# A change to a kernel

A Trainium2 kernel in raw Bass. Each change is traced through the code before it is run; then its result is given, and at the end why.

## The inputs

From the reference program:

~~~python
D_MODEL = 2048
BATCH = 1
SEQ = 512
DEPTH = 1
ATTN_HEADS = 8
ATTN_QK_DIM = 64
ATTN_V_DIM = 2 * ATTN_QK_DIM
ATTN_QK_WIDTH = ATTN_HEADS * 2 * ATTN_QK_DIM
ATTN_WIDTH = ATTN_HEADS * ATTN_V_DIM
Q_BLOCK = 128
MLSTM_HEADS = 4
MLSTM_QK_DIM = 128
MLSTM_V_DIM = 256
MLSTM_QK_WIDTH = MLSTM_HEADS * MLSTM_QK_DIM
MLSTM_WIDTH = MLSTM_HEADS * MLSTM_V_DIM
CONV_WIDTH = 4
CHUNK = 64
N_MEM = 256
CROSS_HEADS = 4
CROSS_HEAD_DIM = 128
CROSS_WIDTH = CROSS_HEADS * CROSS_HEAD_DIM
D_FF = 4 * D_MODEL
EPS = 1e-6
IN_WIDTHS = (ATTN_QK_WIDTH, ATTN_QK_WIDTH, ATTN_WIDTH, 2 * MLSTM_QK_WIDTH, MLSTM_WIDTH, MLSTM_WIDTH, MLSTM_HEADS, MLSTM_HEADS, D_MODEL, D_MODEL)
IN_WIDTH = sum(IN_WIDTHS)
kernel_name = "hybrid_diffattn_mlstm_gated_block"
_drawn_inputs = setup_inputs
def setup_inputs(seed: int = 0) -> dict:
    key = jax.random.key(seed)
    ks = iter(jax.random.split(key, 40))
    f32 = jnp.float32
    def normal(shape, scale):
        return jax.random.normal(next(ks), shape, f32) * scale
    def gain(shape):
        return 1.0 + normal(shape, 0.02)
    L = DEPTH
    return {
        "x": normal((BATCH, SEQ, D_MODEL), 1.0),
        "mem": normal((BATCH, N_MEM, D_MODEL), 1.0),
        "norm_mix": gain((L, D_MODEL)),
        "w_in": normal((L, D_MODEL, IN_WIDTH), D_MODEL ** -0.5),
        "b_igate": normal((L, MLSTM_HEADS), 0.1),
        "b_fgate": jnp.broadcast_to(jnp.linspace(3.0, 6.0, MLSTM_HEADS, dtype=f32), (L, MLSTM_HEADS)) + normal((L, MLSTM_HEADS), 0.1),
        "conv_w": normal((L, CONV_WIDTH, 2 * MLSTM_QK_WIDTH), CONV_WIDTH ** -0.5),
        "conv_b": normal((L, 2 * MLSTM_QK_WIDTH), 0.02),
        "lam_q1": normal((L, ATTN_QK_DIM), 0.1),
        "lam_k1": normal((L, ATTN_QK_DIM), 0.1),
        "lam_q2": normal((L, ATTN_QK_DIM), 0.1),
        "lam_k2": normal((L, ATTN_QK_DIM), 0.1),
        "attn_norm": gain((L, ATTN_V_DIM)),
        "mlstm_norm": gain((L, MLSTM_WIDTH)),
        "w_attn_br": normal((L, ATTN_WIDTH, D_MODEL), ATTN_WIDTH ** -0.5),
        "w_mlstm_br": normal((L, MLSTM_WIDTH, D_MODEL), MLSTM_WIDTH ** -0.5),
        "w_out": normal((L, D_MODEL, D_MODEL), D_MODEL ** -0.5),
        "norm_cross": gain((L, D_MODEL)),
        "norm_mem": gain((L, D_MODEL)),
        "w_cq": normal((L, D_MODEL, CROSS_WIDTH), D_MODEL ** -0.5),
        "w_ckv": normal((L, D_MODEL, 2 * CROSS_WIDTH), D_MODEL ** -0.5),
        "w_co": normal((L, CROSS_WIDTH, D_MODEL), CROSS_WIDTH ** -0.5),
        "norm_mlp": gain((L, D_MODEL)),
        "w_up": normal((L, D_MODEL, D_FF), D_MODEL ** -0.5),
        "w_down": normal((L, D_FF, D_MODEL), D_FF ** -0.5),
        "norm_final": gain((D_MODEL,)),
    }
def setup_inputs(seed=0):
    import zlib
    import numpy as np
    out = dict(_drawn_inputs(seed))
    spreads = {}
    factors = {'norm_mix': 3.127,
     'b_igate': 64.0,
     'conv_b': 8.0,
     'lam_k1': 8.0,
     'lam_q2': 8.0,
     'attn_norm': 7.312,
     'mlstm_norm': 8.0,
     'norm_cross': 8.0,
     'norm_mem': 8.0,
     'norm_mlp': 9.848,
     'norm_final': 7.45}
    for name, (base, spread) in spreads.items():
        noise = np.random.default_rng([zlib.crc32(name.encode()), seed]).standard_normal(out[name].shape)
        drawn = base * np.exp(spread * noise) if base else spread * noise
        out[name] = __import__('jax').numpy.asarray(drawn.astype(out[name].dtype))
    for name, factor in factors.items():
        out[name] = (out[name] * factor).astype(out[name].dtype)
    return out
~~~

## The kernel

This version passes the check below. Parts that the changes do not touch are left out, as marked.

~~~python
import math
from contextlib import ExitStack
import numpy as np
import concourse.bass as bass
from concourse import mybir
F32 = mybir.dt.float32
F32R = mybir.dt.float32r
ACT = mybir.ActivationFunctionType
ALU = mybir.AluOpType
AX = mybir.AxisListType.X
P = 128
SEQ = 512
D = 2048
NT = SEQ // P
KD = D // P
# ... lines 16 to 26 left out
BLK = 512
# ... lines 28 to 35 left out
B_ABR, B_MBR, B_OUT, B_CQ, B_CO, B_FF = 18, 22, 26, 30, 31, 35
# ... lines 37 to 39 left out
UP_FRESH = ("P1", "P2", "P7")
UNITS = 14
RING = 4
N_UP = 16
N_BLOCKS = 32
OPERANDS = ("P1", "P4", "P2", "P5", "P6", "P7", "P3")
OPERANDS_Q7 = ("P1", "P4", "P2", "P5", "C12", "P6", "P7", "P3")
OPERAND_POS = {"P1": 4, "P4": 4, "P2": 5, "P5": 8, "C12": 9, "P6": 10, "P7": 11, "P3": 12}
SUM_POS = {"S1": 6, "S2": 7, "S3": 10, "S4": 11}
# ... lines 49 to 54 stand in the diff
SUM_STORES = (2, 4, 2)
SUM_LOADS = ((5, 5), (3, 0))
class Wide_no:
    def __init__(self, i, loads):
        self.turn, self.first, self.rows, self.opens, self.loaded = 0, i, i % 2, i % 2 == 0, 16 * (loads + i % 2 + 1)
    def units(self, i):
        return UNITS * self.first + i
# ... lines 62 to 67 left out
class Block_no:
    def __init__(self, turn, per, first):
        self.turn, self.per, self.first = turn, per, first
    def of(self, n, i=0):
        return self.turn * (self.per * n) + (self.first * n + i)
# ... lines 73 to 75 left out
    def units(self, i):
        return self.of(UNITS, UNITS * N_WIDE + i)
# ... lines 78 to 81 left out
    def loads(self):
        return self.of(16, 512 + 16)
    def next(self, by=1):
        return Block_no(self.turn, self.per, self.first + by)
def operand_list(b):
    return OPERANDS_Q7 if isinstance(b.turn, int) and b.of(1) >= N_UP - 2 else OPERANDS
def operands_before(b, name):
    extra = 1 if isinstance(b.turn, int) and b.of(1) == N_UP - 1 else 0
# ... lines 90 to 95 stand in the diff
def stage_before(b, name):
    i = operand_list(b).index(name)
    per = (3, 2, 2)[i % STAGES]
    extra = 1 if isinstance(b.turn, int) and b.of(1) == N_UP - 1 and i % STAGES == 1 else 0
    return b.of(per, extra + i // STAGES)
def uses_before(blk, m):
    return blk - (1 if m >= 2 and blk >= 2 else 0)
# ... lines 103 to 106 left out
        self.eng, self.sem, self.n, self.turn = eng, sem, 0, 0
# ... lines 108 to 111 left out
def hybrid_layer(nc, x, mem, norm_mix, w_in, b_igate, b_fgate, conv_w, conv_b, lam_q1, lam_k1, lam_q2, lam_k2,
# ... lines 113 to 115 left out
    KB = 1024
    NG = NT * MH
    def at(name, offset, shape, dt=F32):
        return nc.alloc_sbuf_tensor_at(name, shape, dt, offset=int(offset))
# ... lines 120 to 159 left out
    RAW = cursor[0]
# ... lines 161 to 164 left out
    A = RAW + 64 * KB
# ... lines 166 to 193 left out
    S = R2 + 32 * KB + 256
# ... lines 195 to 218 left out
    cqT = at("cqT", S + 2 * KB, [P, CH, SEQ])
    probT = [at("probT0", S + 10 * KB, [P, SEQ]), at("probT1", R + 24 * KB, [P, SEQ])]
    fhi = [at(f"fhi{s}", RAW + (32 + 4 * s) * KB, [P, 2 * BLK], F32R) for s in range(RING)]
    flo = [at(f"flo{s}", RAW + (48 + 4 * s) * KB, [P, 2 * BLK], F32R) for s in range(RING)]
    flat = [at(f"flat{s}", RAW + s * 8 * KB, [P, 4 * BLK]) for s in range(4)]
    assert mix_end - mix_start >= 4 * KB
    mix = [at("mix0", mix_start, [P, 2 * BLK]), at("mix1", S + 18 * KB, [P, 2 * BLK])]
# ... lines 226 to 237 stand in the diff
    c11 = (c11_0, c11_1)
    operand_tile = {"P4": c22, "P2": c21, "C12": c12, "P5": s1, "P6": s2, "P7": c12, "P3": c21}
    x_half = [at("x_half0", S + 2 * KB, [P, 2, D]), at("x_half1", R + 16 * KB, [P, 2, D])]
    SIDE_AT = ({"P1": A, "P2": A + 8 * KB, "P6": A + 32 * KB, "P7": A + 40 * KB, "P5": R, "P4": R + 8 * KB, "P3": A + 16 * KB},
               {"P1": A + 24 * KB, "P2": A + 48 * KB, "P6": A + 56 * KB, "P7": R2, "P5": R2 + 8 * KB, "P4": R2 + 16 * KB,
                "P3": R2 + 24 * KB})
    sides = [{n: at(f"side_{n}_{i}", SIDE_AT[i][n], [P, 2, 4, 256], F32R) for n in PRODUCTS} for i in range(2)]
    side_c12 = at("side_c12", A + 32 * KB, [P, 2, 4, 256], F32R)
    gain_f = at("gain_f", A, [P, D])
    junk_l = [at(f"junk_l{m}", A + (8 + 4 * m) * KB, [P, D // 2]) for m in range(NT)]
    junk_r = [at(f"junk_r{i}", (A + (40 + 2 * i) * KB) if i < 4 else R + 2 * (i - 4) * KB, [P, BLK]) for i in range(2 * NT)]
    sum_place = [at(f"sum_place{i}", (R, R + 8 * KB, R2 + 16 * KB, R + 16 * KB)[i], [P, 2, 4, 256], F32R) for i in range(4)]
    sum_f = [at(f"sum_f{i}", (R, R + 8 * KB, R2 + 16 * KB)[i] + 4 * KB, [P, 4, 256]) for i in range(3)]
    wide_mix = [[at(f"wide_mix{i}_{u}", (R2, R)[i] + (24 + 4 * u) * KB, [P, 2 * BLK]) for u in range(2)] for i in range(2)]
    CK = S + 14 * KB
# ... lines 253 to 260 stand in the diff
    hid_dram = nc.dram_tensor("hid_scratch", [8, 8, P, 2, 2, BLK], F32).ap()
    sem = nc.alloc_semaphore
    vec_loaded, if_loaded, fin_loaded = (
        sem(n) for n in ("vec_loaded", "if_loaded", "fin_loaded"))
    mo_loaded = sem("mo_loaded")
    x_again = [sem(f"x_again{j}") for j in range(4)]
# ... lines 267 to 275 left out
    bank_free = [sem(f"bank_free{m}") for m in range(4)]
# ... lines 277 to 302 left out
    x2_sq, x2T_full, x2T_hi, x3_sq, f_stat, f_rs_ok = (
        sem(n) for n in ("x2_sq", "x2T_full", "x2T_hi", "x3_sq", "f_stat", "f_rs_ok"))
    x_part = sem("x_part")
# ... lines 306 to 309 left out
    unit_hi, unit_lo, unit_used, act_read, dve_read, hid_ready, sum_ready, side_hi, side_lo, mix_w_ready, pair_free = (
        sem(n) for n in ("unit_hi", "unit_lo", "unit_used", "act_read", "dve_read", "hid_ready", "sum_ready", "side_hi",
                         "side_lo", "mix_w_ready", "pair_free"))
    def wait_bank(eng, blk, m, n_last, turn=0, per=4, last_bank=3):
# ... lines 314 to 317 left out
    def freed(blk, m, turn=0):
        return turn + (uses_before(blk, m) + 1)
    def score_bank(h, half):
        return (acc if h % 2 else aux)[half]
    def x_parts(name):
        return X_PARTS.index(name) + 1
    def bank_pair(s, name):
        i = PRODUCTS.index(name) % 2
# ... lines 326 to 333 stand in the diff
        return part.rearrange("p (k n) -> p k n", k=2 if down else 4)
    def piece_of(slot, half, down):
        n = BLK if down else 256
        return tiles(flat[slot][:], down)[:, :, n * half:n * (half + 1)]
    def operand_source(b, name):
        return c11[b.first % 2] if name == "P1" else operand_tile[name]
    UP_SLOT = {"P1": (0, 0), "P2": (1, 0), "P7": (0, 0), "P5": (0, 1), "P4": (1, 1)}
    DOWN_SLOT = {"P1": (0, 0), "P2": (1, 0), "P7": (0, 1), "P5": (0, 0), "P4": (1, 0), "P3": (1, 1)}
# ... lines 342 to 378 left out
    def cols(k, n=P):
        return slice(k * n, (k + 1) * n)
# ... lines 381 to 383 left out
    def _(sp):
        def load(n, slot, src, turn=0, per=0):
# ... lines 386 to 410 left out
        def load_wide(slot, b, first_column, ready, count):
            k = 8 * (slot // 2) + 4 * b.rows + 2 * (slot % 2)
            sp.wait_ge(ready, count)
            sp.dma_start(tiles(flat[slot][:], True), w_in_v[:, k:k + 2, first_column:first_column + 2 * BLK]).then_inc(raw_loaded[slot], 16)
        def load_sum(rows, name, p, used):
            sp.wait_ge(unit_used, used)
# ... lines 417 to 433 left out
        for g, lo in enumerate((9, 10, 13, 14)):
            sp.wait_ge(unit_lo, values_1.units(lo))
# ... lines 436 to 440 left out
        sp.dma_start(place_at(0), sums_at(0, "P6")).then_inc(place_loaded(0), 16)
        sp.dma_start(place_at(1), sums_at(0, "P7")).then_inc(place_loaded(1), 16)
# ... lines 443 to 445 left out
        sp.dma_start(place_at(3), sums_at(0, "P5")).then_inc(place_loaded(3), 16)
# ... lines 447 to 455 left out
        for g, lo in enumerate((9, 10, 13, 14)):
            sp.wait_ge(unit_lo, state_values_1.units(lo))
# ... lines 458 to 461 left out
        def gate_tile(k):
            if 2 <= k < KD + 2:
                sp.wait_ge(bank_free[(k - 2) % 4], freed(B_ABR + (k - 2) // 4, (k - 2) % 4))
            elif k >= KD + 2:
                sp.wait_ge(ys_ready, k - 1 - KD)
            sp.dma_start(gate_in[k % 2][:], gates_dram[k // 4, :, cols(k % 4, SEQ)]).then_inc(gate_loaded[k % 2], 16)
        def residual(j):
            sp.dma_start(xs[:, :, cols(j, BLK)], x_v[:, :, cols(j, BLK)]).then_inc(x_again[j], 16)
# ... lines 470 to 476 left out
        for j in range(1, 8):
# ... lines 478 to 480 left out
            if j == 6:
                sp.wait_ge(hm_lo, KD // 2)
# ... lines 483 to 507 left out
        def load_side(i, q, name, used=None):
            src = hid_dram[q, PRODUCTS.index(name)].rearrange("q p h a n -> p (q h a n)")
            if used is not None:
                sp.wait_ge(unit_used, used)
            sp.dma_start(sides[i][name][:].bitcast(F32).rearrange("p h k n -> p (h k n)"), src).then_inc(side_loaded[i][PRODUCTS.index(name) // 4], 16)
# ... lines 513 to 533 left out
        first = Block_no(0, 2, 0)
        for slot in range(4):
            load_up(slot, first, lo_ready, G_FF - 3 + slot)
            for j in {2: (0,), 3: (1, 2, 3)}.get(slot, ()):
                for m in range(4):
                    sp.wait_ge(bank_free[m], freed(B_CO + j, m))
                sp.dma_start(x2_dram[:, :, cols(j, BLK)], xs[:, :, cols(j, BLK)]).then_inc(x2_stored, 16)
# ... lines 541 to 639 left out
    def _(act):
        step = Steps(act, act_step)
        def split(n, turn=0, per=0):
# ... lines 643 to 665 left out
        def evac(blk, m, n_last, dst, src, turn=0, last_bank=3):
# ... lines 667 to 681 left out
        for first, count, src in ((V_MIX, 16, norm_mix), (V_MEM, 16, norm_mem), (V_CROSS, 16, norm_cross),
                                  (V_MLP, 16, norm_mlp), (V_CB, 8, conv_b), (V_ATT, 1, attn_norm), (V_ML, 8, mlstm_norm)):
# ... lines 684 to 711 left out
        def score_operands_hi(h, first=False):
# ... lines 713 to 761 left out
                    wide_copy(first, {5: "P1", 9: "P6", 11: "P7"}[n], tile)
# ... lines 763 to 765 left out
                    wide_copy(first, "P3", tile)
                unit_split_hi(second, n, True)
        wide_hi(values_0, values_1, 2, value_tile)
        act.wait_ge(unit_used, values_1.units(12))
        split(G_K)
        act.wait_ge(unit_used, values_1.units(UNITS))
        for j in range(2):
            for g in range(4):
                split(G_K + 4 * j + g + 1)
                if j and g == 0:
                    act.wait_ge(bank_free[0], freed(B_K, 0))
# ... lines 777 to 780 left out
        nc.scalar.activation(wif_parts[:, :, 0:2 * MH], wif_raw[:], ACT.Copy).then_inc(wif_hi_ok, 1)
        def gate_evac(blk, m, n_last, turn):
            wait_bank(act, blk, m, n_last, turn)
            nc.scalar.activation(gate_out[:, m, :], acc[m][:], ACT.Tanh, scale=0.5).then_inc(bank_free[m], 1)
        def gate_store(blk, turn, first):
            act.wait_ge(bank_free[3], freed(blk, 3, turn))
            act.dma_start(gates_dram[ds(turn + first, 1)].rearrange("a p n -> p (a n)"),
                          gate_out[:].rearrange("p k t -> p (k t)")).then_inc(gate_stored, 16)
        def attention_head(h, first=False, last=False):
            for g in range(NT):
                n, done = (g + 1) * P, h * NT + (g + 1)
                act.wait_ge(max_ready, done)
# ... lines 793 to 809 left out
                act.wait_ge(mixT_full, done)
                nc.scalar.activation(wmixT[:, 0:n], aux[2][:, 0:n], ACT.Copy).then_inc(mixT_ready, 1)
                if g == 3:
                    gate_evac(B_GATE, 1, G_GATE + 3, h)
                act.wait_ge(att_full, done)
# ... lines 815 to 819 left out
        attention_head(0, first=True)
# ... lines 821 to 827 left out
        nc.scalar.activation(ifT[:], aux[0][0:4 * MH, :], ACT.Copy).then_inc(ifT_ready, 1)
        wide_hi(state_values_0, state_values_1, RING, state_value_tile)
        act.wait_ge(unit_used, state_values_1.units(12))
        split(G_MQK)
        act.wait_ge(unit_used, state_values_1.units(UNITS))
        def silu_exponential(k):
            act.wait_ge(bank_free[k % 4], freed(B_MQK + k // 4, k % 4))
# ... lines 835 to 838 left out
        for j in range(2):
            for g in range(4):
# ... lines 841 to 845 left out
                if j == 0:
                    for k in (2 * g, 2 * g + 1):
                        nc.scalar.activation(br_hi[:, k, :], aqT[:, k, :], ACT.Copy).then_inc(att_hi, 1)
# ... lines 849 to 871 left out
        for m in range(4):
            nc.scalar.activation(moT[:, 4 + m, :], acc[m][:], ACT.Tanh, scale=0.5).then_inc(bank_free[m], 1)
# ... lines 874 to 884 left out
        def output_hi(k):
            act.wait_ge(hm_ready, 2 * (NG - MH + k // 2 + 1))
            nc.scalar.activation(br_hi[:, k, :], hmT[:, k, :], ACT.Copy).then_inc(hm_hi, 1)
# ... lines 888 to 902 left out
        for j in range(4):
            for g in range(2):
                split(G_MBR + 2 * j + g + 1)
            for k in range(4 * j, 4 * j + 4):
                act.wait_ge(ys_ready, k + 1)
                nc.scalar.activation(act_hi[:, k, :], ysum[k % 2][:], ACT.Copy).then_inc(y_hi, 1)
        def squares(blk, m, j, done, before, turn=0):
            act.wait_ge(bank_free[m], freed(blk, m, turn))
            if before is not None:
                act.wait_ge(done, before)
            nc.scalar.activation(junk[:], xs[:, m, cols(j, BLK)], ACT.Square, accum_out=x_sums[:, m, j:j + 1]).then_inc(done, 1)
# ... lines 914 to 942 left out
        for h in range(CH):
            act.wait_ge(cT_full, 2 * h + 1)
            nc.scalar.activation(probT[0][:], aux[2][:], ACT.Copy).then_inc(cT_act, 1)
# ... lines 946 to 950 left out
            nc.scalar.activation(coT_hi[:, h, :], acc[2 + h % 2][:], ACT.Copy).then_inc(co_hi, 1)
        def mlp_input(k):
            kk, bank = k % 8, aux[k % 4][:].rearrange("p (t n) -> p t n", t=2)
            act.wait_ge(x2T_full, k + 1)
            gain = vec[:, V_MLP + k:V_MLP + k + 1]
            if k < 8:
                nc.scalar.activation(b11_hi[:, kk, :], bank[:, 0], ACT.Identity, scale=gain)
                nc.scalar.activation(x_top[:, kk], bank, ACT.Identity, scale=gain).then_inc(x2T_hi, 1)
            else:
                nc.scalar.activation(x_low[:, :, 0, kk, :], bank, ACT.Identity, scale=gain)
                nc.scalar.activation(x_low_f[:, :, 1, kk, :], bank, ACT.Identity, scale=gain).then_inc(x2T_hi, 1)
        block0 = Block_no(0, 2, 0)
        for j in range(4):
# ... lines 964 to 974 left out
            squares(B_CO + j, 3, j, x2_sq, 4 * j + 3)
        act.wait_ge(granule_used, G_FF)
        unit_split_hi(block0, 2, False)
        unit_split_hi(block0, 3, False)
        for k in range(12, KD):
            mlp_input(k)
        act.wait_ge(x_part, x_parts("T2 b"))
        nc.scalar.activation(t2_hi[:], x_top[:, :, 0], ACT.Copy).then_inc(x2T_hi, 1)
# ... lines 983 to 1006 stand in the diff
            if name in ("P1", "P4", "P2", "C12"):
                act.wait_ge(hid_ready, b.of(8, 2 * ("P1", "P4", "P2", "C12").index(name) + 2))
            else:
                act.wait_ge(sum_ready, b.of(4, 8 + ("P5", "P6", "P7", "P3").index(name) + 1))
            st = stage(b, name)
            if not b.opens or operand_list(b).index(name) >= STAGES:
                act.wait_ge(stage_stored[st], 16 * SUM_STORES[st] + stage_before(b, name) * 16)
            nc.scalar.activation(staged[st][:, 0], operand_source(b, name)[:], ACT.Copy).then_inc(side_hi, 1)
        def store_operand(b, name):
            i = 7 if name == "C12" else PRODUCTS.index(name)
            dst = hid_dram[ds(b.turn * (b.per // 2) + b.first // 2, 1), i, :, :, b.first % 2, :].rearrange("q p h n -> p (q h) n")
            act.wait_ge(side_lo, operands_before(b, name) + 1)
            act.dma_start(dst, staged[stage(b, name)][:].bitcast(F32)).then_inc(stage_stored[stage(b, name)], 16)
        def operands_at(b, n):
            for name in operand_list(b):
                if OPERAND_POS[name] == n - 1:
                    store_operand(b, name)
            if n == 0:
# ... lines 1025 to 1030 stand in the diff
                    operand_hi(b, name)
        def up_block(b):
            first = isinstance(b.turn, int) and b.of(1) == 0
            for n in range(UNITS):
                if n in (5, 9, 11):
                    product_read(b, {5: "P1", 9: "P6", 11: "P7"}[n])
                if not first or n >= RING:
                    unit_split_hi(b, n, False)
                if first and n == 5:
                    nc.scalar.activation(t1_hi[:], t1_f[:], ACT.Copy).then_inc(x2T_hi, 1)
                if first and n == 6:
                    act.wait_ge(x_part, x_parts("P6 lo"))
                    nc.scalar.activation(x_top_r[:, :, 0], x_top[:, :, 1], ACT.Copy).then_inc(x2T_hi, 1)
# ... lines 1044 to 1067 left out
        for n in range(8):
            act.wait_ge(raw_loaded[2 * (n // 4) + n % 2], last.loads())
            act.wait_ge(unit_used, last.units(n - RING + 1))
            nc.scalar.activation(tiles(fhi[ring(last, n)][:], True), plain_source(n), ACT.Copy).then_inc(unit_hi, 1)
# ... lines 1072 to 1075 left out
        def left_scale(m):
# ... lines 1077 to 1079 left out
            nc.scalar.activation(left, left, ACT.Copy, scale=f_rs[:, m:m + 1]).then_inc(out_left, 1)
# ... lines 1081 to 1089 left out
    def _(dve):
        step = Steps(dve, dve_step)
        def split(n, turn=0, per=0):
# ... lines 1093 to 1116 left out
        def transposed_lo(k, hi_ok, bank, dst, hi, gain, done):
            dve.wait_ge(hi_ok, k + 1)
            nc.vector.scalar_tensor_tensor(out=dst, in0=bank, scalar=vec[:, gain + k:gain + k + 1], in1=hi.bitcast(F32),
                                           op0=ALU.mult, op1=ALU.subtract).then_inc(done, 1)
# ... lines 1121 to 1149 left out
        for m in range(4):
            wait_bank(dve, B_CKV, m, G_CKV + 3)
            nc.vector.tensor_tensor(ckT[:, m, :], acc[m][:, 0:MEM], rs_row[:], ALU.mult).then_inc(bank_free[m], 1)
# ... lines 1153 to 1162 left out
        nc.vector.tensor_scalar(lam_s[0:1, 1:2], lam_s[0:1, 0:1], -LAM_INIT, None, ALU.add).then_inc(lam_val, 1)
# ... lines 1164 to 1173 left out
        def x_sum(rows, name):
            f, f1, f2 = sum_f[SUM_PLACE[name]], sum_f[SUM_PLACE["P5"]], sum_f[SUM_PLACE["P6"]]
            done = 4 * (1 - rows) + SUM_ORDER.index(name)
            def hi(row, half):
                return x_quarter(act_hi, rows, row, half).bitcast(F32)
            def lo(row, half):
# ... lines 1180 to 1187 left out
            if done:
                dve.wait_ge(sum_ready, done)
# ... lines 1190 to 1193 left out
        def x_sum_lo(rows, name):
            p = SUM_PLACE[name]
            dve.wait_ge(side_hi, 4 * (1 - rows) + SUM_ORDER.index(name) + 1)
            nc.vector.tensor_tensor(sum_place[p][:, 1], sum_f[p][:], sum_place[p][:, 0].bitcast(F32), ALU.subtract).then_inc(side_lo, 1)
        def wide_land(b, name, tile):
            half, side_ = LAND[name]
            i = PRODUCTS.index(name)
            dve.wait_ge(unit_used, b.units(2 * i + 2))
# ... lines 1202 to 1206 left out
        dve.wait_ge(xT_hi_ok, KD)
        dve.wait_ge(xT_lo_ok, KD)
# ... lines 1209 to 1235 left out
                            wide_land(b, {7: "P2", 13: "P5"}[n], tile)
                    else:
                        if n == 1:
                            wide_land(first, "P4", tile)
# ... lines 1240 to 1245 left out
            wide_land(second, "P4", tile)
            split(next_granule)
            wide_land(second, "P3", tile)
# ... lines 1249 to 1270 left out
        def attention_head(h, last=False):
            step.turn = h * steps_per_head
            step(nc.vector.tensor_scalar(alibi[:], alibi[:], 0.5, None, ALU.mult))
            for g in range(NT):
                n, done = (g + 1) * P, h * NT + (g + 1)
# ... lines 1276 to 1391 left out
        def unit_first(u):
# ... lines 1393 to 1395 left out
            nc.vector.tensor_tensor(ew[:], aux[0][:, 0:P], above[:], ALU.add).then_inc(masked_ready, 1)
# ... lines 1397 to 1402 left out
        def unit_second(u):
# ... lines 1404 to 1418 left out
            elif u < NG - MH:
                nc.vector.scalar_tensor_tensor(out=state[:, h, :], in0=state[:, h, :], scalar=weight[:, 3, u:u + 1],
                                               in1=aux[3][:, 0:MV + 1], op0=ALU.mult, op1=ALU.add).then_inc(c_ready, 1)
# ... lines 1422 to 1433 left out
        def attention_part(j, m):
# ... lines 1435 to 1437 left out
            nc.vector.scalar_tensor_tensor(out=y1T[:, k, :], in0=gate_in[k % 2][:], scalar=1.0, in1=acc[m][:],
                                           op0=ALU.add, op1=ALU.mult).then_inc(bank_free[m], 1)
# ... lines 1440 to 1442 left out
        def output_gate(half):
# ... lines 1444 to 1446 left out
            else:
                dve.wait_ge(bank_free[3], freed(B_MO + 1, 3))
# ... lines 1449 to 1482 left out
        for j in range(4):
            for g in range(2):
                split(G_MBR + 2 * j + g + 1)
            for m in range(4):
                k = 4 * j + m
                dve.wait_ge(gate_loaded[k % 2], ((KD + k) // 2 + 1) * 16)
                wait_bank(dve, B_MBR + j, m, G_MBR + 2 * j + 1)
                nc.vector.scalar_tensor_tensor(out=ysum[k % 2][:], in0=gate_in[k % 2][:], scalar=1.0, in1=acc[m][:],
                                               op0=ALU.add, op1=ALU.mult).then_inc(bank_free[m], 1)
                dve.wait_ge(bank_free[m], freed(B_MBR + j, m))
                nc.vector.tensor_tensor(ysum[k % 2][:], ysum[k % 2][:], y1T[:, k, :], ALU.add).then_inc(ys_ready, 1)
# ... lines 1494 to 1498 left out
        for j in range(4):
# ... lines 1500 to 1504 left out
            for m in range(4):
# ... lines 1506 to 1510 left out
                nc.vector.scalar_tensor_tensor(out=xs[:, m, cols(j, BLK)], in0=acc[m][:], scalar=0.5,
                                               in1=xs[:, m, cols(j, BLK)], op0=ALU.mult, op1=ALU.add).then_inc(bank_free[m], 1)
# ... lines 1513 to 1539 left out
        def cross_output_lo(h):
            dve.wait_ge(co_hi, h + 1)
            nc.vector.tensor_tensor(coT_lo[:, h, :], acc[2 + h % 2][:], coT_hi[:, h, :].bitcast(F32), ALU.subtract).then_inc(co_lo, 1)
# ... lines 1543 to 1562 left out
        def top_inputs(g):
            k = slice(4 * g, 4 * g + 4)
            dve.wait_ge(x2T_hi, 4 * g + 4)
            nc.vector.tensor_tensor(b11_lo[:, k], x_top[:, k, 0], b11_hi[:, k].bitcast(F32), ALU.subtract).then_inc(x_part, 1)
            input_sum(g, "T1").then_inc(x_part, 1)
        def low_sums(g):
            dve.wait_ge(x2T_hi, 8 + 4 * g + 4)
# ... lines 1570 to 1579 left out
        def sum_lo(i, out, source, hi):
            dve.wait_ge(x2T_hi, KD + i)
            nc.vector.tensor_tensor(out, source, hi.bitcast(F32), ALU.subtract).then_inc(x_part, 1)
        block0 = Block_no(0, 2, 0)
        for j in range(4):
# ... lines 1585 to 1589 left out
            for m in range(4):
                wait_bank(dve, B_CO + j, m, G_CO + j)
                nc.vector.tensor_tensor(xs[:, m, cols(j, BLK)], acc[m][:], xs[:, m, cols(j, BLK)], ALU.add).then_inc(bank_free[m], 1)
# ... lines 1593 to 1600 left out
        def mlp_scale():
            dve.wait_ge(x2_sq, 16)
            step(nc.vector.reduce_sum(m_sum[:], x_sums[:], AX))
            step(nc.vector.tensor_scalar(m_var[:], m_sum[:], 1.0 / D, EPS, ALU.mult, ALU.add))
            step(nc.vector.reciprocal(m_inv[:], m_var[:]))
        low_sums(1)
        low_lo(0, 1)
        weight_sum(block0, "a1", False)
        weight_sum(block0, "b1", False)
        sum_lo(1, t2_lo[:], x_top[:, :, 0], t2_hi[:])
# ... lines 1611 to 1623 stand in the diff
                dve.wait_ge(hid_ready, b.of(8, 8))
            else:
                dve.wait_ge(sum_ready, b.of(4, 8 + k))
            first = c11[b.first % 2]
            out, p, q, op = ((s1, c12, c22, ALU.add), (s2, s1, first, ALU.subtract), (c12, first, c12, ALU.subtract),
                             (c21, c21, s2, ALU.subtract))[k]
            nc.vector.tensor_tensor(out[:], p[:], q[:], op).then_inc(sum_ready, 1)
        def operand_lo(b, name):
            st = stage(b, name)
            dve.wait_ge(side_hi, operands_before(b, name) + 1)
            nc.vector.tensor_tensor(staged[st][:, 1], operand_source(b, name)[:], staged[st][:, 0].bitcast(F32),
                                    ALU.subtract).then_inc(side_lo, 1)
# ... lines 1636 to 1641 stand in the diff
                    feature_sum(b, name)
            for name in operand_list(b):
                if OPERAND_POS[name] == n:
                    operand_lo(b, name)
        def up_block(b):
            first = isinstance(b.turn, int) and b.of(1) == 0
            for n in range(UNITS):
# ... lines 1649 to 1668 left out
        def land(b, name):
            half, side_ = LAND[name]
            d, i = b.first - N_UP, PRODUCTS.index(name)
            dve.wait_ge(unit_used, b.units(2 * i + 2))
# ... lines 1673 to 1731 left out
        for m in range(NT):
            dve.wait_ge(z_full, m + 1)
            for j in range(2):
                nc.vector.scalar_tensor_tensor(out=tile_cols(m, 2 + j), in0=z_bank(m, j)[:], scalar=m_inv[:, m:m + 1],
                                               in1=tile_cols(m, 2 + j), op0=ALU.mult, op1=ALU.add).then_inc(z_landed, 1)
# ... lines 1737 to 1746 left out
    def _(pe):
        def product(blk, n, granules, operands, turn=0, blk_per=1, n_per=0, banks=4, width=BLK, hooks=None, inputs=None,
                    tile_input=None):
            hooks = hooks or {}
            for g in range(granules):
# ... lines 1752 to 1758 left out
                for m in range(banks):
                    if g == 0 and blk + m > 0 and uses_before(blk, m) > 0:
                        pe.wait_ge(bank_free[m], turn * blk_per + uses_before(blk, m))
# ... lines 1762 to 1798 left out
        def memory_scales():
            pe.wait_ge(rs_diag_ok, MT)
            pe.wait_ge(pool_const, 2)
            pe.wait_ge(memT_hi_ok, KD - 3)
            pe.wait_ge(memT_lo_ok, KD - 3)
# ... lines 1804 to 1824 left out
        pe.wait_ge(xT_hi_ok, KD)
        pe.wait_ge(xT_lo_ok, KD)
# ... lines 1827 to 1831 left out
        def wide_unit(b, n, bank_ready, sum_loads):
# ... lines 1833 to 1836 left out
            if u == 0:
# ... lines 1838 to 1844 left out
                elif name == "P6":
                    pe.wait_ge(side_lo, 8)
# ... lines 1847 to 1852 left out
            w_hi, w_lo = (f[ring(b, n)][:].rearrange("p (k n) -> p k n", k=2) for f in (fhi, flo))
            for m, bank in enumerate(pair):
                for i in range(2):
                    k = 2 * u + i
                    nc.tensor.matmul(bank[:], a_hi[:, k, cols(m)], w_hi[:, i, :], start=k == 0 and name in FRESH, stop=False,
                                     skip_group_check=True)
                    nc.tensor.matmul(bank[:], a_hi[:, k, cols(m)], w_lo[:, i, :], start=False, stop=False,
                                     skip_group_check=True)
                    ins = nc.tensor.matmul(bank[:], a_lo[:, k, cols(m)], w_hi[:, i, :], start=False, stop=k == 3,
                                           skip_group_check=True)
            ins.then_inc(unit_used, 1)
        def queries_out(p):
            for m in (2 * p, 2 * p + 1):
                pe.wait_ge(bank_free[m], freed(B_Q + 1, m))
# ... lines 1867 to 1939 left out
        def gates_out(p):
            for m in (2 * p, 2 * p + 1):
                pe.wait_ge(bank_free[m], freed(B_GATE + HEADS - 1, m))
# ... lines 1943 to 1999 left out
        def waits(hi, lo, turn=0, per=0):
            def inputs(g):
                pe.wait_ge(hi, turn * per + GR * (g + 1))
                pe.wait_ge(lo, turn * per + GR * (g + 1))
# ... lines 2004 to 2009 left out
        def residual_transposes(k, blk, full, hi, lo):
            def piece():
                for m in range(4):
                    pe.wait_ge(bank_free[m], freed(blk + k // 4, m))
                if k >= 4:
                    pe.wait_ge(hi, k - 3)
                    if lo:
                        pe.wait_ge(lo, k - 3)
# ... lines 2018 to 2023 left out
        def cross_scores(h):
            pe.wait_ge(bank_free[h], freed(B_CQ, h))
            if h == 0:
                pe.wait_ge(x1T_lo, KD)
            if h == 1:
                pe.wait_ge(bank_free[0], freed(B_CQ, 0))
# ... lines 2030 to 2040 left out
        for h in range(CH):
# ... lines 2042 to 2053 left out
            nc.tensor.matmul(acc[2 + h % 2][:], cv[:, 1, cols(h)], probT[1][:], start=False, stop=True).then_inc(co_full, 1)
# ... lines 2055 to 2062 left out
        for j in range(4):
            hooks = x2_tiles(j - 1) if j else {}
            product(B_CO + j, G_CO + j, 1, tokens(coT_hi, coT_lo), hooks=hooks, tile_input=None if j else head_output)
        def up_unit(b, n, hooks=None):
            first = isinstance(b.turn, int) and b.of(1) == 0
            name, u = PRODUCTS[n // 2], n % 2
            pe.wait_ge(unit_lo, b.units(n + 1))
# ... lines 2070 to 2097 stand in the diff
                    ins.then_inc(unit_used, 1)
                for piece in (hooks or {}).get(m, ()):
                    piece()
        def down_unit(b, n):
            name, u, d = PRODUCTS[n // 2], n % 2, b.first - N_UP
            i_ = (d // 2) % 2
            pe.wait_ge(unit_lo, b.units(n + 1))
            if u == 0:
                if d % 2 == 0 and name in ("P1", "P5"):
                    h, loads = (0, 4) if name == "P1" else (1, 3)
# ... lines 2108 to 2115 stand in the diff
            w_hi, w_lo = (f[ring(b, n)][:].rearrange("p (k n) -> p k n", k=2) for f in (fhi, flo))
            for m, bank in enumerate(bank_pair(d % 2, name)):
                for i in range(2):
                    k = 2 * u + i
                    nc.tensor.matmul(bank[:], a_hi[:, k, cols(m)], w_hi[:, i, :], start=k == 0 and name in FRESH, stop=False,
                                     skip_group_check=True)
                    nc.tensor.matmul(bank[:], a_hi[:, k, cols(m)], w_lo[:, i, :], start=False, stop=False,
                                     skip_group_check=True)
                    ins = nc.tensor.matmul(bank[:], a_lo[:, k, cols(m)], w_hi[:, i, :], start=False, stop=k == 3,
                                           skip_group_check=True)
            ins.then_inc(unit_used, 1)
# ... lines 2127 to 2129 left out
        def plain_step(m, j, n, k0):
            w_hi, w_lo = (f[ring(last, n)][:].rearrange("p (k n) -> p k n", k=2) for f in (fhi, flo))
            for i in range(2):
                a_hi, a_lo = plain_side(m, k0 + i)
                bank = z_bank(m, j)[:]
# ... lines 2135 to 2159 left out
        for n in range(4):
# ... lines 2161 to 2166 left out
            ins.then_inc(unit_used, 1)
# ... lines 2168 to 2190 left out
~~~

## The check

Each version is built for the chip and then run in the instruction-level simulator with its race detector on. The run must end, and the outputs must be finite and agree with the reference within bounds. A version can fail by a data race, a semaphore race, a deadlock, NaN or inf, wrong values, a read of memory that it has not written, or a refusal by the build. The simulator fills memory that was never written with NaN and refuses most reads of bytes that still belong to an earlier tile.

## Change 1, to the kernel above

~~~diff
--- before.py
+++ after.py
@@ -49,6 +49,8 @@
 UP_MIX_POS = {0: "a0", 1: "b0", 2: "a1", 3: "b1", 5: "c0", 6: "c1", 8: "d0", 9: "d1"}
 DOWN_MIX_POS = {0: "a0", 1: "b0", 2: "a1", 3: "b1", 4: "c0", 5: "c1", 7: "d0", 8: "d1"}
 STAGES = 3
+MERGED = ("P2", "P3", "P4", "P5")
+READS = ("C11 h", "C11", "C22 h", "C22", "C21 h", "C21", "C12")
 N_WIDE = 4
 SUM_PLACE = {"P5": 2, "P6": 0, "P3": 1, "P7": 1}
 SUM_ORDER = ("P5", "P6", "P3", "P7")
@@ -90,6 +92,8 @@
     return b.of(7, 8 + extra + operand_list(b).index(name))
 def operands_until(b, by):
     return 8 + b.of(7, 1 - 7 * by + 7 if isinstance(b.turn, int) and b.of(1) == N_UP - 1 and by == 1 else 7 - 7 * by)
+def reads(b, name, by=0):
+    return b.of(len(READS), READS.index(name) + 1 - len(READS) * by)
 def stage(b, name):
     return operand_list(b).index(name) % STAGES
 STAGE_TOTAL = tuple((N_UP - 2) * n + 2 * len(OPERANDS_Q7[i::STAGES]) for i, n in enumerate((3, 2, 2)))
@@ -226,12 +230,14 @@
     b11_hi, b11_lo = (at(f"b11_{n}", A + 8 * i * KB, [P, 8, 256], F32R) for i, n in enumerate(("hi", "lo")))
     x_low, x_low_f = (at(n, A + 32 * KB, [P, 2, 2, 8, 256], dt) for n, dt in (("x_low", F32R), ("x_low_f", F32)))
     x_top, x_top_r = (at(n, R + 16 * KB, [P, 8, 2, 256], dt) for n, dt in (("x_top", F32), ("x_top_r", F32R)))
-    t1_hi, t1_lo = (at(f"t1_{n}", S + (2 + 8 * i) * KB, [P, 8, 256], F32R) for i, n in enumerate(("hi", "lo")))
+    t1, t3 = at("t1", S + 2 * KB, [P, 2, 8, 256], F32R), at("t3", A + 16 * KB, [P, 2, 8, 256], F32R)
+    t1_hi, t1_lo, t3_hi, t3_lo = t1[:, 0], t1[:, 1], t3[:, 0], t3[:, 1]
     t2_hi, t2_lo = (at(f"t2_{n}", R + 8 * i * KB, [P, 8, 256], F32R) for i, n in enumerate(("hi", "lo")))
-    t3_hi, t3_lo = (at(f"t3_{n}", A + (16 + 8 * i) * KB, [P, 8, 256], F32R) for i, n in enumerate(("hi", "lo")))
     t1_f, t3_f = at("t1_f", S + 10 * KB, [P, 8, 256]), at("t3_f", A + 24 * KB, [P, 8, 256])
     x_operand = {"P1": (b11_hi, b11_lo), "P2": (x_low[:, 0, 0], x_low[:, 0, 1]), "P3": (x_low[:, 1, 0], x_low[:, 1, 1]),
                  "P7": (t3_hi, t3_lo), "P6": (t2_hi, t2_lo), "P5": (t1_hi, t1_lo), "P4": (x_top_r[:, :, 0], x_top_r[:, :, 1])}
+    x_both = {"P2": lambda k: x_low[:, 0, :, k], "P3": lambda k: x_low[:, 1, :, k], "P4": lambda k: x_top_r[:, k],
+              "P5": lambda k: t1[:, :, k], "P7": lambda k: t3[:, :, k]}
     staged = [at(f"staged{i}", R2 + 4 * i * KB, [P, 2, BLK], F32R) for i in range(STAGES)]
     c11_0, c11_1, c21, c22, c12, s1, s2, xc1, xc2, xv1 = (at(n, R2 + (12 + 2 * i) * KB, [P, BLK]) for i, n in enumerate(
         ("c11_0", "c11_1", "c21", "c22", "c12", "s1", "s2", "xc1", "xc2", "xv1")))
@@ -253,8 +259,10 @@
     ckT = at("ckT", CK, [P, CH, MEM])
     cv = at("cv", CK + 4 * KB, [P, MT, CH * P])
     assert 3648 + MH * (MV + 1) * 4 <= 9 * KB
-    acc = [nc.alloc_psum_tensor(f"acc{m}", [P, BLK], F32) for m in range(4)]
-    aux = [nc.alloc_psum_tensor(f"aux{m}", [P, BLK], F32) for m in range(4)]
+    acc_pair = [nc.alloc_psum_tensor(f"acc{m}", [P, 2, BLK], F32) for m in range(2)]
+    aux_pair = [nc.alloc_psum_tensor(f"aux{m}", [P, 2, BLK], F32) for m in range(2)]
+    acc = [acc_pair[m // 2][:, m % 2] for m in range(4)]
+    aux = [aux_pair[m // 2][:, m % 2] for m in range(4)]
     gates_dram = nc.dram_tensor("gates_scratch", [9, P, 4 * SEQ], F32).ap()
     x2_dram = nc.dram_tensor("x2_scratch", [P, NT, D], F32).ap()
     sums_dram = nc.dram_tensor("sums_scratch", [2, 4, P, 2, 4, 256], F32).ap()
@@ -326,8 +334,14 @@
         return (aux[2:4], aux[0:2])[i] if s == 0 else (acc[0:2], acc[2:4])[i]
     def up_bank(b, name):
         if name in ("P7", "P4"):
-            return acc[3]
-        return acc[2] if name == "P2" else acc[b.first % 2]
+            return aux_pair[0]
+        return aux_pair[1] if name == "P2" else acc_pair[b.first % 2]
+    def up_result(b, name):
+        return up_bank(b, name)[:, :, 0:256]
+    def up_low(b, name):
+        return up_bank(b, name)[:, :, 256:512]
+    def in_halves(t):
+        return t[:].rearrange("p (m n) -> p m n", m=2)
     def ring(b, n):
         return (UNITS * b.first + n) % RING
     def tiles(part, down):
@@ -983,24 +997,20 @@
         act.wait_ge(x_part, x_parts("T3 b"))
         nc.scalar.activation(t3_hi[:], t3_f[:], ACT.Copy).then_inc(x2T_hi, 1)
         def product_read(b, name):
-            k = ("P1", "P6", "P7").index(name)
+            k = ("P1", "P6", "P7", "P3").index(name)
             act.wait_ge(unit_used, b.units(2 * PRODUCTS.index(name) + 2))
             if isinstance(b.turn, int) and b.of(1) == 0:
                 if k == 0:
                     act.wait_ge(x2_stored, 64)
+            elif k == 3:
+                act.wait_ge(side_lo, b.of(7, 8))
             else:
-                act.wait_ge(dve_read, b.of(3, (1, 3, 2)[k] - 3))
-            nc.scalar.activation((xc1, xc2, xv1)[k][:], up_bank(b, name)[:], ACT.Copy).then_inc(act_read, 1)
+                act.wait_ge(dve_read, reads(b, ("C11 h", "C21 h", "C22 h")[k], 1))
+            nc.scalar.activation(in_halves((xc1, xc2, xv1, c12)[k]), up_result(b, name), ACT.Copy).then_inc(act_read, 1)
         def feature(b, k):
             c = (c11[b.first % 2], c22, c21, c12)[k]
-            if k < 3:
-                act.wait_ge(dve_read, b.of(3, k + 1))
-                nc.scalar.activation(c[:], c[:], ACT.Relu).then_inc(hid_ready, 1)
-            else:
-                act.wait_ge(unit_used, b.units(UNITS))
-                if not isinstance(b.turn, int) or b.of(1):
-                    act.wait_ge(side_lo, b.of(7, 8))
-                nc.scalar.activation(c[:], up_bank(b, "P3")[:], ACT.Relu).then_inc(hid_ready, 1)
+            act.wait_ge(dve_read, reads(b, ("C11", "C22", "C21", "C12")[k]))
+            nc.scalar.activation(c[:], c[:], ACT.Relu).then_inc(hid_ready, 1)
             act.wait_ge(hid_ready, b.of(8, 2 * k + 1))
             nc.scalar.activation(c[:], c[:], ACT.Square).then_inc(hid_ready, 1)
         def operand_hi(b, name):
@@ -1025,6 +1035,8 @@
                 feature(b, 1)
             if n == 3:
                 feature(b, 2)
+                product_read(b, "P3")
+            if n == 5:
                 feature(b, 3)
             for name in operand_list(b):
                 if OPERAND_POS[name] == n:
@@ -1611,13 +1623,17 @@
         sum_lo(2, t3_lo[:], t3_f[:], t3_hi[:])
         def hidden(b, name):
             k = ("C11", "C22", "C21").index(name)
-            done, bank, add, c = (("P2", up_bank(b, "P2"), xc1, c11[b.first % 2]), ("P5", up_bank(b, "P5"), xv1, c22),
-                                  ("P4", up_bank(b, "P4"), xc2, c21))[k]
+            done, add, c = (("P2", xc1, c11[b.first % 2]), ("P5", xv1, c22), ("P4", xc2, c21))[k]
             dve.wait_ge(unit_used, b.units(2 * PRODUCTS.index(done) + 2))
-            dve.wait_ge(act_read, b.of(3, (1, 3, 2)[k]))
+            dve.wait_ge(act_read, b.of(4, (1, 3, 2)[k]))
             if not isinstance(b.turn, int) or b.of(1) > (k == 0):
                 dve.wait_ge(side_lo, operands_until(b, 2 if k == 0 else 1))
-            nc.vector.tensor_tensor(c[:], bank[:], add[:], ALU.add).then_inc(dve_read, 1)
+            nc.vector.tensor_tensor(in_halves(c), up_result(b, done), in_halves(add), ALU.add).then_inc(dve_read, 1)
+            dve.wait_ge(dve_read, reads(b, name + " h"))
+            nc.vector.tensor_tensor(in_halves(c), up_low(b, done), in_halves(c), ALU.add).then_inc(dve_read, 1)
+        def last_hidden(b):
+            dve.wait_ge(act_read, b.of(4, 4))
+            nc.vector.tensor_tensor(in_halves(c12), up_low(b, "P3"), in_halves(c12), ALU.add).then_inc(dve_read, 1)
         def feature_sum(b, name):
             k = ("S1", "S2", "S3", "S4").index(name)
             if k == 0:
@@ -1636,6 +1652,8 @@
         def before_unit(b, n):
             if n == 1:
                 hidden(b, "C21")
+            if n == 4:
+                last_hidden(b)
         def behind_unit(b, n):
             for name in ("S1", "S2", "S3", "S4"):
                 if SUM_POS[name] == n:
@@ -2070,28 +2088,34 @@
             if u == 0:
                 if name == "P1":
                     if first:
-                        pe.wait_ge(bank_free[0], freed(B_CO + 3, 0))
+                        for m in range(2):
+                            pe.wait_ge(bank_free[m], freed(B_CO + 3, m))
                     elif not isinstance(b.turn, int) or b.of(1) > 1:
                         pe.wait_ge(hid_ready, b.of(8, -16 + 7))
-                elif name == "P2" and not first:
-                    pe.wait_ge(dve_read, b.of(3, -3 + 1))
+                elif name == "P2" and first:
+                    pe.wait_ge(x2T_hi, KD)
+                elif name == "P2":
+                    pe.wait_ge(dve_read, reads(b, "C11", 1))
                 elif name == "P7" and not first:
-                    pe.wait_ge(dve_read, b.of(3, -3 + 3))
+                    pe.wait_ge(dve_read, reads(b, "C21", 1))
                 elif name in ("P6", "P5", "P4"):
-                    pe.wait_ge(act_read, b.of(3, ("P6", "P5", "P4").index(name) + 1))
+                    pe.wait_ge(act_read, b.of(4, ("P6", "P5", "P4").index(name) + 1))
                 elif name == "P3":
-                    pe.wait_ge(dve_read, b.of(3, 2))
+                    pe.wait_ge(dve_read, reads(b, "C22"))
             if first:
                 pe.wait_ge(x_part, x_parts(f"{name} lo" + (" " + "ab"[u] if name in ("P1", "P2", "P3") else "")))
             x_hi, x_lo = x_operand[name]
             w_hi, w_lo = (f[ring(b, n)][:].rearrange("p (k n) -> p k n", k=4) for f in (fhi, flo))
             for m in range(2):
-                bank = up_bank(b, name)[:, 256 * m:256 * (m + 1)]
+                bank, both = up_bank(b, name)[:, m, 0:256], up_bank(b, name)[:, m].rearrange("p (h n) -> p h n", h=2)
                 for i in range(4):
                     k = 4 * u + i
-                    nc.tensor.matmul(bank, w_hi[:, i, cols(m)], x_hi[:, k, :], start=name in UP_FRESH and n % 2 == 0 and m == 0 and i == 0,
-                                     stop=False, skip_group_check=True)
-                    nc.tensor.matmul(bank, w_hi[:, i, cols(m)], x_lo[:, k, :], start=False, stop=False, skip_group_check=True)
+                    fresh = name in UP_FRESH and u == 0 and i == 0
+                    if name in MERGED:
+                        nc.tensor.matmul(both, w_hi[:, i, cols(m)], x_both[name](k), start=fresh, stop=False, skip_group_check=True)
+                    else:
+                        nc.tensor.matmul(bank, w_hi[:, i, cols(m)], x_hi[:, k, :], start=fresh, stop=False, skip_group_check=True)
+                        nc.tensor.matmul(bank, w_hi[:, i, cols(m)], x_lo[:, k, :], start=False, stop=False, skip_group_check=True)
                     ins = nc.tensor.matmul(bank, w_lo[:, i, cols(m)], x_hi[:, k, :], start=False, stop=u == 1 and i == 3,
                                            skip_group_check=True)
                 if m == 1:
@@ -2108,8 +2132,10 @@
                     pe.wait_ge(side_loaded[i_][h], b.turn * (b.per * 4 * loads) + (SUM_LOADS[i_][h] * 16 + (d // 4 + 1) * 16 * loads))
                 p = PRODUCTS.index(name)
                 if isinstance(b.turn, int) and b.of(1) == N_UP + 1 and p < 2:
-                    pe.wait_ge(dve_read, 3 * N_UP)
+                    pe.wait_ge(dve_read, len(READS) * N_UP)
                     pe.wait_ge(hid_ready, 8 * N_UP - 1)
+                if isinstance(b.turn, int) and b.of(1) == N_UP and p < 2:
+                    pe.wait_ge(dve_read, len(READS) * (N_UP - 1) + READS.index(("C11", "C21")[p]) + 1)
                 if p >= 2:
                     pe.wait_ge(pair_free, b.pairs(p - 1))
             a_hi, a_lo = sides[i_][name][:, 0], sides[i_][name][:, 1]
~~~

### Trace

1. The diff in order.
- It adds `MERGED`, `READS` (7 entries) and `reads()`.
- `t1` and `t3` become single [P,2,8,256] tiles, and `x_both` is added.
- PSUM becomes four two-bank tensors, with `acc[m]` and `aux[m]` as views.
- `up_bank` now returns `aux_pair[0]` (P7, P4), `aux_pair[1]` (P2) or `acc_pair[b.first % 2]`. `up_result`, `up_low` and `in_halves` are added.
- `product_read` gains P3, writing c12. `feature(b, 3)` moves to n == 5.
- `hidden` becomes two adds, and `last_hidden` runs at n == 4.
- The PE waits are recounted, four products use a merged matmul, and `down_unit` gains a wait at block 16.

2. Addresses. The old t1_hi and t1_lo stood at S+2 and S+10 KiB. `t1` is 2·8·256·4 = 16 KiB at S+2, so its second half starts at S+10. `t3` at A+16 gives A+24 likewise. Both match the old layout, so no SBUF is added.

3. PSUM size. Four tensors of 2·512·4 = 4 KiB fill 16 KiB per partition. Each `acc_pair[m // 2][:, m % 2]` is one whole bank, and the sizes remain legal. Slices such as `aux[2:4]` are still list slices.

4. Does the merged matmul fit one bank and compute the right product? `both` is [P,2,256], or 512 fp32, in one bank. The moving operand has the same shape:
- `x_low[:, 0, :, k]` is the hi row and the lo row of P2.
- `x_top_r[:, k]` is the P4 pair.
- `t1[:, :, k]` steps 2048 elements between hi and lo.

Columns 0:256 receive w_hi·x_hi plus w_lo·x_hi, and 256:512 receive w_hi·x_lo. The sum is the old three-term product. Both parts of `x_both` are the bytes that `x_operand` already named, written as F32R.

5. Are the written-bits right in the high half? P1 starts with `u == 0 and i == 0`, once for each m, and each m now has its own bank.
- `start` clears that bank's bits and writes only 0:256. The high half keeps stale data with clear bits.
- P6 touches 0:256 only.
- P5's first merged write overwrites the high half and adds on the low half. Later writes add.
- P7 starts `aux_pair[0]` low, and P4's first merged write overwrites the high half and adds on the low half there.
- P2 starts with all 512 columns.

The Trainium skill's PSUM page says a matmul without the first flag adds where the bit is set and overwrites where it is clear. No stale value enters.

6. Algebra. `xc1` is P1, and C11 adds P2's two halves. `xv1` is P7, and C22 adds acc low (P1+P6+P5) and acc high (P5's part). `xc2` is P1+P6, and C21 adds P7+P4 low and P4 high. C12 copies acc low after P3 and adds the high half, P5 plus P3. Each half is counted once.

7. `act_read` counts. ACT order is P1, P6, P7 in block b, then P3 of b at n = 3 of the next block, before P1 of b+1 at n = 5. For b = 0 the values are 1, 2, 3, 4, and P1 of block 1 gives 5 = 4·1+1. PE waits 4b+1, 4b+2 and 4b+3 for P6, P5 and P4. These agree.

8. `dve_read` counts. The intended order is C11 h, C11, C22 h, C22, then C21 h and C21 at n = 1 of the next block, and C12 at n = 4. The position of C11 within `up_block` is in lines 1649 to 1668, left out. It needs P1's ACT read, which is issued at ACT's n = 5, so a place after `last_hidden` fits. The printed lines do not contradict this order. P3 waits 7b+4, after C22's last bank read.

9. Reuse of banks. P2 waits C11 of b−1 (7(b−1)+2), and P7 waits C21 of b−1 (7(b−1)+6). P1 of block b ≥ 2 waits `hid_ready` 8(b−2)+7, the Relu of C12 for b−2. That Relu waits for `last_hidden`, the last reader of that acc pair. For b = 2 this is 7 and for b = 15 it is 111.

10. Do ACT and DVE meet in one bank? ACT reads P3's pair at next n = 3, and DVE reads it after `act_read` 4b+4. C22's read precedes P3's matmuls. P7 is read by ACT before P4, and C21 follows P4. C11 uses `aux_pair[1]`, while ACT reads P1 from acc. No pair is free to overlap.

11. Is c12 overwritten early? P3's `product_read` waits `side_lo` 7b+8 for b > 0. At b = 15 this is 113. Block 14's list has P7, the last use of c12, at index 6, giving 8+98+7 = 113. This closes it. The Relu waits `dve_read` for C12, and S1 at 6 waits `hid_ready` 8b+8.

12. Same-engine hazard in `hidden`. The second add reads c, which the first wrote, and `dve.wait_ge(dve_read, reads(b, name + " h"))` stands between them. The vector page demands such a wait. Each add has one PSUM input, and the two-bank reads keep partitions on dim 0.

13. First use of aux by block 0. The residual transposes fill `aux[k % 4]`, read by ACT. P2 waits `x2T_hi` KD = 16, after all sixteen. P7 follows on PE. Could this block PE from issuing those transposes? `up_unit` has hooks, and the calls are left out. With transposes ahead of unit 2 the wait is met, since ACT splits units 2 and 3 first and then runs `mlp_input(12..15)`. A transpose hooked behind unit 2 or later would hang. The printed lines do not show one.

14. First use of acc. P1 of block 0 waits `bank_free[0]` and `[1]`, matching `acc_pair[0]`. Block 1 takes acc[2] and acc[3]. The transposes of k = 12 wait for all four `bank_free` at B_CO+3, and PE issues them before P2's inputs can exist.

15. Hand-over to down. Block 16 puts P1 on aux[2:4], last used by C11 of 15, and waits 105+2 = 107. Its P2 on aux[0:2] waits 105+6 = 111, C21. Block 17 uses the acc banks and waits 112. DVE gives 111 at n = 1 and 112 at n = 4 of block 16, without needing block 17, so no cycle appears.

16. Weighing. No fault is found in counts, banks, bits or algebra. The riskiest access is block 0's P2 writing aux after the transposes, closed by `pe.wait_ge(x2T_hi, KD)`. The residual doubt is a hang from hidden hook placement, or C11's hidden position on DVE. The forecast is a pass.

Verdict before the run: it passes the check (chance of passing: 82 in 100).

### Result

The version passed the check. It also gave the right result on a Trainium2 chip.

## Why change 1 passed

A near version failed with a data race:

~~~text
PsumBankConflict: PSUM bank conflict (core 0): PE WRITE(aux1) and the earlier Activation READ(aux1) both use PSUM bank 6, partitions 0-31, and nothing orders them: the earlier instruction is Activation instruction #681 and engine PE is only synchronized with Activation instructions through #674.
Prior Instruction I-2604 : ACT Activation out=[dt.float32@x_low_f_201_set+3584:[[8192, 128], [4096, 2], [1, 256]]] in=[dt.float32@aux1_set:[[1024, 128], [1, 512]], 0, dt.float32@vec_51_set+62:[[128, 128], [1, 1]], 0] func=ActivationFunctionType.Identity  update:S[x2T_hi]++1
[cut]
~~~

From that version to this one:

~~~diff
--- before.py
+++ after.py
@@ -2093,5 +2093,7 @@
                     elif not isinstance(b.turn, int) or b.of(1) > 1:
                         pe.wait_ge(hid_ready, b.of(8, -16 + 7))
-                elif name == "P2" and not first:
+                elif name == "P2" and first:
+                    pe.wait_ge(x2T_hi, KD)
+                elif name == "P2":
                     pe.wait_ge(dve_read, reads(b, "C11", 1))
                 elif name == "P7" and not first:
~~~

The place most likely to break is block 0's first write to `aux_pair[1]`. The old `up_bank` put P2 on `acc[2]`, so the up products never touched the aux banks. The new one returns `aux_pair[1]`, whose two banks are `aux[2]` and `aux[3]`. These also hold the residual transposes that `mlp_input` reads through `aux[k % 4]`.

The near version had no aux wait for block 0's P2. Its message names an Activation read of `aux1`, bank 6, into `x_low_f` at offset 3584 = 2048 + 1536, which is kk = 6. That is k = 14, and 14 % 4 = 2 gives `aux[2]`. PE was synchronized with Activation through #674, while the read is #681. The PE instruction is not printed; it is likely P2's first matmul. So the `x_part` wait left there did not cover k = 14.

The passing version differs in `elif name == "P2" and first:` with `pe.wait_ge(x2T_hi, KD)`. Each `mlp_input` increments `x2T_hi` once, so 16 means all sixteen reads have ended. P7's later write to `aux_pair[0]` follows on PE and is covered too.

The deciding rule stands in the message and in the Trainium skill's PSUM page: accesses by two engines to one bank and quadrant must be ordered.

The trace in hindsight. Step 13 decided it: it found the aux reuse and the wait for 16. Steps 8 and 13 rested on left-out lines, namely C11's place on DVE and the hooks that issue the transposes. The pass settles both doubts: neither placement hangs. Step 14's "before P2's inputs can exist" was not shown by printed lines for the first half of P2; the printed `x2T_hi` wait is what puts all sixteen `mlp_input` reads ahead of P2. The recounts agree: `hid_ready` 7 and 111, `side_lo` 113, and `dve_read` 107, 111 and 112.

To carry over. When a change moves a product to other PSUM banks, find the last reader of those banks from the preceding phase and check that the first block waits for it, since the steady-state waits may exempt that block.
